# A change to a kernel

A Trainium2 kernel in raw Bass. Each change is traced through the code before it is run; then its result is given, and at the end why.

## The inputs

From the reference program:

~~~python
D_MODEL = 1024
BATCH = 1
SEQ = 256
DEPTH = 2
DEC_BATCH = 8
DEC_SEQ = 1
PAST_LEN = 2048
PAGE_SIZE = 128
MIX_DIM = 2 * D_MODEL
RWKV_DIM = MIX_DIM // 2
RWKV_HEAD = 64
RWKV_HEADS = RWKV_DIM // RWKV_HEAD
DECAY_LORA = 64
AAA_LORA = 64
GATE_LORA = 160
RWKV_PROJ = 3 * RWKV_DIM + DECAY_LORA + AAA_LORA + GATE_LORA
RWKV_GN_EPS = 64e-5
SC_DIM = MIX_DIM // 4
SC_WIDTH = 3
SC_PROJ = 3 * SC_DIM
SSM_DIM = MIX_DIM // 4
SSM_HEADDIM = 64
SSM_HEADS = SSM_DIM // SSM_HEADDIM
SSM_GROUPS = 2
SSM_STATE = 128
SSM_CONV = 4
SSM_CONV_DIM = SSM_DIM + 2 * SSM_GROUPS * SSM_STATE
SSM_PROJ = SSM_DIM + SSM_CONV_DIM + SSM_HEADS
SSD_CHUNK = 128
IN_COLS = RWKV_PROJ + SC_PROJ + SSM_PROJ
D_FF = 2816
NORM_EPS = 1e-6
kernel_name = 'hymba_rwkv7_shortconv_mamba2_macaron_step'
~~~

The reference program's inputs, by name, type and shape:

~~~text
x_prompt: float32 [1, 256, 1024]
x_sample: float32 [8, 1, 1024]
state_rwkv_shift: float32 [2, 8, 3360]
state_rwkv_wkv: float32 [2, 8, 16, 64, 64]
state_sc_buf: float32 [2, 8, 2, 512]
state_ssm_conv: float32 [2, 8, 3, 1024]
state_ssm: float32 [2, 8, 8, 64, 128]
norm_ffn1: float32 [2, 1024]
ffn1_w_in: float32 [2, 1024, 5632]
ffn1_w_out: float32 [2, 2816, 1024]
norm_mix: float32 [2, 1024]
w_in: float32 [2, 1024, 6440]
rwkv_mu: float32 [2, 3360]
rwkv_w0: float32 [2, 1024]
rwkv_w2: float32 [2, 64, 1024]
rwkv_a0: float32 [2, 1024]
rwkv_a2: float32 [2, 64, 1024]
rwkv_g2: float32 [2, 160, 1024]
rwkv_k_k: float32 [2, 1024]
rwkv_k_a: float32 [2, 1024]
rwkv_r_k: float32 [2, 16, 64]
rwkv_ln_w: float32 [2, 1024]
rwkv_ln_b: float32 [2, 1024]
sc_conv_w: float32 [2, 3, 512]
sc_norm: float32 [2, 512]
ssm_conv_w: float32 [2, 4, 1024]
ssm_conv_b: float32 [2, 1024]
ssm_dt_bias: float32 [2, 8]
ssm_A_log: float32 [2, 8]
ssm_D: float32 [2, 8]
ssm_norm: float32 [2, 512]
w_out: float32 [2, 2048, 1024]
norm_ffn2: float32 [2, 1024]
ffn2_w_in: float32 [2, 1024, 5632]
ffn2_w_out: float32 [2, 2816, 1024]
norm_final: float32 [1024]
~~~

## The kernel

This version passes the check below. Parts that the changes do not touch are left out, as marked.

~~~python
from contextlib import ExitStack
import numpy as np
import concourse.bass as bass
from concourse import mybir
F32 = mybir.dt.float32
F32R = mybir.dt.float32r
ALU = mybir.AluOpType
ACT = mybir.ActivationFunctionType
AX = mybir.AxisListType
P = 128
D = 1024
T = 256
NS = 8
N = T + NS
DEPTH = 2
KT = D // P
FF = 2816
FT = FF // P
HS = 64
RT = 8
# ... lines 21 to 28 left out
C = 64
NCH = T // C
NORM_EPS = 1e-6
GN_EPS = 64e-5
DECAY = float(np.exp(-0.5))
LN_SCALE = 2.0 ** 20
LEVELS = (2, 4, 8, 16, 32)
ROWS_A = (("norm_ffn1", 8), ("norm_mix", 8), ("norm_ffn2", 8), ("rwkv_mu", 27), ("rwkv_w0", 8), ("rwkv_a0", 8),
          ("rwkv_k_k", 8), ("rwkv_k_a", 8), ("rwkv_r_k", 8), ("rwkv_ln_w", 8), ("rwkv_ln_b", 8))
ROWS_B = (("sc_conv_w", 12), ("sc_norm", 4), ("ssm_conv_w", 32), ("ssm_conv_b", 8), ("ssm_norm", 4))
# ... lines 39 to 45 left out
def shape_constants():
    i = np.arange(P)
    same = (i[:, None] // C) == (i[None, :] // C)
    parts = {}
    parts["ident"] = np.eye(P)
    parts["mean"] = np.full((P, P), 1.0 / D)
# ... lines 52 to 58 stand in the diff
    parts["levels"] = np.concatenate([level(b).T for b in LEVELS], 1) * 1.0
    t = np.arange(T)
    parts["neg"] = np.concatenate([np.where(t[None, :] >= i[:, None], 0.0, -1e30),
                                   np.where(i[None, :] >= i[:, None], 0.0, -1e30)], 1)
    one = np.zeros((P, 8, P))
    pair = np.zeros((P, 4, P))
# ... lines 65 to 69 left out
    parts["scan"] = np.tile((np.arange(C + 1) > 0) * 1.0, NCH)[None, :].repeat(P, 0)
# ... lines 71 to 85 left out
    def s(self, name):
        if name not in self.named:
            self.named[name] = self.sem(name)
        return self.named[name]
    def sb(self, name, shape, dt=F32):
        return self.ctx.enter_context(self.nc.sbuf_tensor(f"{self.tag}_{name}", shape, dt))
# ... lines 92 to 95 left out
                def _(pool):
                    for s in self.sems:
                        pool.sem_clear(s)
# ... lines 99 to 109 left out
        self.used = st.sem("half_used")
# ... lines 111 to 123 left out
        for (k, c0, w), src in self.pieces[p]:
# ... lines 125 to 131 left out
        p, _, w, k = self.halves[n]
# ... lines 133 to 139 left out
        _, _, w, k = self.halves[n]
# ... lines 141 to 144 left out
        _, _, w, k = self.halves[n]
# ... lines 146 to 153 left out
class Env:
    def const(self, name):
        at, n = CONST_WHERE[name]
        return self.cst[:, at:at + n]
# ... lines 158 to 204 left out
        for it in range(FT // 2):
# ... lines 206 to 226 left out
            def _(sp):
                for p in range(len(pieces)):
                    ws.load(sp, p)
            @block.gpsimd
            def _(pool):
                for n in range(0, OUT, 2):
                    ws.split_lo(pool, n)
# ... lines 234 to 308 left out
def load_stage(nc, env, d):
    with Stage(nc, "load") as st:
        xp = st.sb("x_rows", [P, 2, D])
        xs = st.sb("x_sample_rows", [NS, D])
        cst_in, rows_in, turned = st.sem("cst_in"), st.sem("rows_in"), st.sem("x_turned")
# ... lines 314 to 316 left out
            def _(sp):
                sp.dma_start(env.cst[:], d["cst"]).then_inc(cst_in, 16)
                sp.dma_start(xp[:], d["x_prompt"][0].rearrange("(a p) f -> p a f", p=P)).then_inc(rows_in, 16)
                sp.dma_start(xs[:], d["x_sample"].rearrange("b a f -> (b a) f")).then_inc(rows_in, 16)
            @block.gpsimd
            def _(pool):
                for i, v in enumerate((NORM_EPS, GN_EPS, 1.0)):
                    pool.memset(env.eps[:, i:i + 1], v).then_inc(eps_set, 1)
            @block.tensor
            def _(pe):
                pe.wait_ge(cst_in, 16)
                pe.wait_ge(rows_in, 32)
                for k in range(KT):
                    for a in range(2):
                        pe.transpose(env.ps[:, k, a * P:(a + 1) * P], xp[:, a, k * P:(k + 1) * P], env.const("ident"))
                    pe.transpose(env.ps[:, k, T:N], xs[:, k * P:(k + 1) * P],
                                 env.const("ident")[0:NS, 0:NS]).then_inc(turned, 1)
            @block.vector
            def _(dve):
                for k in range(KT):
                    dve.wait_ge(turned, k + 1)
                    dve.tensor_copy(env.x[:, k], env.ps[:, k, 0:N]).then_inc(copied, 1)
def vector_stage(nc, env, layer, d):
    with Stage(nc, "vec") as st:
        rows = st.sb("vector_rows", [P, 2, P])
# ... lines 342 to 345 left out
        turned, copied, derived = st.sem("rows_turned"), st.sem("cols_copied"), st.sem("cols_derived")
        a_done = st.sem("ssm_a_done")
        loads = []
        for which, group in ((0, ROWS_A), (1, ROWS_B)):
            for name, n in group:
                src = d[name][layer]
                at = COL[name] - which * P
                if name in ("rwkv_r_k", "sc_conv_w", "ssm_conv_w"):
                    src = src.rearrange("a b -> (a b)")
# ... lines 355 to 364 left out
        ps = env.ps
        nb = sum(n for _, n in ROWS_B)
        with nc.Block() as block:
            @block.gpsimd
            def _(pool):
                pool.memset(rows[:], 0.0).then_inc(zeroed, 1)
                pool.memset(shift[:, RWKV_PROJ:XT * P], 0.0).then_inc(zeroed, 1)
            @block.sync
            def _(sp):
                sp.wait_ge(zeroed, 2)
                for dst, src in loads[0::2]:
                    sp.dma_start(dst, src).then_inc(landed, 16)
            @block.scalar
            def _(act):
                act.wait_ge(zeroed, 2)
                for dst, src in loads[1::2]:
                    act.dma_start(dst, src).then_inc(landed, 16)
                act.wait_ge(landed, 16 * len(loads))
                act.activation(env.heads[:, 3:4], env.heads[:, 1:2], ACT.Exp).then_inc(a_done, 1)
            @block.tensor
            def _(pe):
                ident = env.const("ident")
# ... lines 387 to 400 left out
            def _(dve):
                dve.wait_ge(turned, 1)
                dve.tensor_copy(env.cols[:, 0:P + nb], ps[:, 0, 0:P + nb]).then_inc(copied, 1)
                dve.tensor_copy(env.shift[:], ps[:, 1, 0:XT * NS].rearrange("p (m b) -> p m b", b=NS)).then_inc(copied, 1)
                dve.tensor_copy(env.scb[:], ps[:, 2, 0:64].rearrange("p (m j) -> p m j", m=ST)).then_inc(copied, 1)
                dve.tensor_copy(env.conv[:], ps[:, 3, 0:192].rearrange("p (m j) -> p m j", m=8)).then_inc(copied, 1)
                dve.tensor_copy(env.dcol[:], ps[:, 4, 0:4]).then_inc(copied, 1)
                dve.wait_ge(copied, 5)
                dve.tensor_scalar(env.omu[:], env.col("rwkv_mu", 0, XT), -1.0, 1.0, ALU.mult, ALU.add).then_inc(derived, 1)
                dve.tensor_scalar(env.oka[:], env.col("rwkv_k_a", 0, RT), -1.0, 1.0, ALU.mult, ALU.add).then_inc(derived, 1)
                dve.wait_ge(a_done, 1)
                dve.tensor_scalar(env.heads[:, 4:5], env.heads[:, 3:4], -1.0, None, ALU.mult).then_inc(derived, 1)
def final_stage(nc, env, d):
    with Stage(nc, "fin") as st:
        sq, rt, rs = st.sb("fin_sq", [P, KT, N]), st.sb("fin_root", [P, N]), st.sb("fin_rs", [P, N])
        rows, gain = st.sb("gain_rows", [KT, P]), st.sb("gain_cols", [P, KT])
# ... lines 417 to 419 left out
        turned, copied, stored = st.sem("y_turned"), st.sem("y_copied"), st.sem("y_stored")
        ps = env.ps
        with nc.Block() as block:
            @block.sync
            def _(sp):
                sp.dma_start(rows[:], d["norm_final"].rearrange("(r f) -> r f", f=P)).then_inc(gain_in, 16)
                sp.wait_ge(copied, KT)
                sp.dma_start(d["y_prompt"][0].rearrange("(a p) f -> p a f", p=P), yp[:]).then_inc(stored, 16)
                sp.dma_start(d["y_sample"].rearrange("b a f -> (b a) f"), ys[:]).then_inc(stored, 16)
                sp.wait_ge(stored, 32)
            @block.scalar
            def _(act):
                act.activation(sq[:], env.x[:], ACT.Square).then_inc(squared, 1)
                act.wait_ge(summed, 1)
                act.activation(rt[:], ps[:, 6, 0:N], ACT.Sqrt, bias=env.eps[:, 0:1]).then_inc(rooted, 1)
            @block.tensor
            def _(pe):
                ident = env.const("ident")
# ... lines 438 to 466 left out
def projection_stage(nc, env, mix, layer, d):
    with Stage(nc, "proj") as st:
        w = d["w_in"][layer].rearrange("(k p) c -> p k c", p=P)
        pieces, halves, tiles = [], [], []
        def add(c0, widths, kinds):
# ... lines 472 to 479 left out
        for m in range(0, 24, 2):
            c0 = RWKV_PROJ + m * P
            kind = "sc" if m < 12 else ("z" if m < 16 else "xbc")
# ... lines 483 to 492 left out
        ps = env.ps
        with nc.Block() as block:
            @block.sync
            def _(sp):
                for p in range(len(pieces)):
                    ws.load(sp, p)
            @block.gpsimd
            def _(pool):
                pool.memset(prev[:, :, 0:1], 0.0).then_inc(zeroed, 1)
                pool.memset(mix.xs[:, XT - 1], 0.0).then_inc(zeroed, 1)
                pool.memset(mix.last[:, XT - 1], 0.0).then_inc(zeroed, 1)
                pool.memset(mix.xbc[:, :, 0:3], 0.0).then_inc(zeroed, 1)
                for n in range(0, H, 2):
                    ws.split_lo(pool, n)
            @block.scalar
            def _(act):
# ... lines 509 to 514 left out
                for n, (kind, m) in enumerate(tiles):
                    ws.split_hi(act, n + 4)
                    act.wait_ge(ws.used, n + 1)
                    bank, r = ps[:, n % 4, 0:N], halves[n][2]
                    if kind == "rwkv":
# ... lines 520 to 523 left out
                        act.activation(mix.xs[0:r, m], bank[0:r], ACT.Copy,
                                       scale=env.omu[0:r, m:m + 1]).then_inc(act_read, 1)
# ... lines 526 to 553 left out
            def _(pe):
                pe_mean(pe)
                pe_ready(pe)
                for n in range(H):
                    if n >= 4:
                        pe.wait_ge(act_read, n - 3)
                    ws.product(pe, n, ps[0:halves[n][2], n % 4, 0:N], h_hi, h_lo)
# ... lines 561 to 576 left out
def short_mixers_stage(nc, env, mix, layer, d):
    with Stage(nc, "ssm") as st:
        s, ps = st.s, env.ps
        ident, ones, mean = env.const("ident"), env.const("ones"), env.const("mean")
# ... lines 581 to 587 left out
        one_row, cum = st.sb("one_row", [8, T]), st.sb("cum", [8, T])
# ... lines 589 to 595 left out
        outer = st.sb("outer", [P, NS, P])
        diag = st.sb("diag", [P, NS, P])
# ... lines 598 to 605 left out
        with nc.Block() as block:
# ... lines 607 to 628 left out
            def _(pool):
                pool.memset(u[:, :, 0:2], 0.0).then_inc(s("u_zero"), 1)
                pool.memset(one_row[:], 1.0).then_inc(s("one_row"), 1)
                pool.wait_ge(s("spread_in"), 1)
                pool.wait_ge(s("state_in"), 64)
                for m in range(4):
                    dec = spread[:, m, 0:NS].unsqueeze(2).to_broadcast([P, NS, P])
                    pool.tensor_tensor(hst[:, m], hst[:, m], dec, ALU.mult).then_inc(s("hst_decayed"), 1)
            @block.scalar
            def _(act):
# ... lines 639 to 665 left out
                for g in range(2):
                    act.wait_ge(s("ssm_ms"), g + 1)
                    act.wait_ge(s("sc_inv"), 1)
                    act.activation(root[:, g], ps[:, 4 + g, 0:N], ACT.Sqrt, bias=env.eps[:, 0:1],
                                   scale=D / 256).then_inc(s("ssm_root"), 1)
# ... lines 671 to 674 left out
            def _(dve):
# ... lines 676 to 733 left out
                for v in range(4):
                    g, bc = v // 2, v % 2
# ... lines 736 to 818 left out
            def _(pe):
# ... lines 820 to 835 left out
                def row(h):
                    if h >= 2:
                        pe.wait_ge(s("row_read"), h - 1)
                        pe.wait_ge(s("seg_done"), 2 * (h - 1))
                    pe.matmul(ps[:, 7 if h % 2 else 0, 0:T], row8[0:8, h * P:(h + 1) * P], cum[:], start=True,
                              stop=True).then_inc(s("row_ps"), 1)
# ... lines 842 to 919 left out
            def _(sp):
                for p in range(len(pieces)):
                    ws.load(sp, p)
            @block.gpsimd
            def _(pool):
                for n in range(0, len(halves), 2):
                    ws.split_lo(pool, n)
            @block.scalar
            def _(act):
                for n in range(len(halves)):
                    ws.split_hi(act, n)
                    if n < 4:
                        act.activation(yr_hi[:, 2 * n:2 * n + 2], mix.xs[:, 2 * n:2 * n + 2], ACT.Copy).then_inc(y_hi_done, 1)
# ... lines 933 to 947 left out
            def _(pe):
                for n in range(len(halves)):
                    c, second, off = n // 4, n // 2 % 2, n % 2
                    mt = 2 * c + off
                    if mt >= 4 and not second:
                        pe.wait_ge(x_added, mt - 3)
                    if n == 2:
                        pe.wait_ge(y_hi_done, 4)
                        pe.wait_ge(y_lo_done, 4)
                    ws.product(pe, n, env.ps[:, mt % 4, 0:N], (mix.ys_hi, yr_hi)[second], (mix.ys_lo, yr_lo)[second],
                               start=not second, stop=second == 1)
# ... lines 959 to 961 left out
    mix = Mix()
# ... lines 963 to 965 left out
        mix.xs = make(ctx, "xs", [P, XT, N])
        mix.last = make(ctx, "last_rows", [P, XT, 9])
        mix.ys_hi = make(ctx, "y_short_hi", [P, MT - RT, N], F32R)
        mix.ys_lo = make(ctx, "y_short_lo", [P, MT - RT, N], F32R)
# ... lines 970 to 982 left out
        mix.kkn = make("kk_normed", [P, RT, N])
        mix.nb = make("minus_b", [P, RT, N])
        mix.cum = make("cum_decay", [P, RT, NCH, C + 1])
        mix.sws = make("decay_gate_sample", [P, RT, NS])
        mix.g = make("gate", [P, RT, N])
        mix.bonus = make("bonus", [P, RT, N])
# ... lines 989 to 991 left out
def rwkv_prepare(nc, env, mix, layer, d):
    with Stage(nc, "rprep") as st:
        s, ps = st.s, env.ps
# ... lines 995 to 1001 left out
        head = env.const("head")
        with nc.Block() as block:
            @block.sync
            def _(sp):
                sp.dma_start(wa2[0:64, :], d["rwkv_w2"][layer]).then_inc(s("lora_in"), 16)
                sp.dma_start(wa2[64:P, :], d["rwkv_a2"][layer]).then_inc(s("lora_in"), 16)
                sp.dma_start(g2[:], d["rwkv_g2"][layer][0:P]).then_inc(s("lora_in"), 16)
                sp.dma_start(g2b[:], d["rwkv_g2"][layer][P:160]).then_inc(s("lora_in"), 16)
            @block.gpsimd
            def _(pool):
                pool.memset(gates[:, :, :, 0:1], 0.0).then_inc(s("gates_zero"), 1)
                pool.memset(lnb[:], 0.5 * float(np.log(LN_SCALE))).then_inc(s("ln_bias"), 1)
# ... lines 1014 to 1038 left out
            def _(pe):
                pe.wait_ge(s("lora_in"), 64)
                pe.wait_ge(s("lr_done"), 3)
                for p in range(RT):
# ... lines 1043 to 1046 left out
                    pe.matmul(w_ps, wa2[0:64, c], mix.xs[0:64, 24], start=True, stop=True).then_inc(s("lora_ps"), 1)
                    pe.matmul(a_ps, wa2[64:P, c], mix.xs[64:P, 24], start=True, stop=True).then_inc(s("lora_ps"), 1)
                    pe.matmul(g_ps, g2[:, c], mix.xs[:, 25], start=True, stop=False)
                    pe.matmul(g_ps, g2b[:, c], mix.xs[0:32, 26], start=False, stop=True).then_inc(s("lora_ps"), 1)
                pe.wait_ge(s("kk_sq"), 1)
                for p in range(RT):
                    if p >= 2:
                        pe.wait_ge(s("norm_max"), p - 1)
                    pe.matmul(ps[:, 6 + p % 2, 0:N], head, sq[:, p], start=True, stop=True).then_inc(s("norm_ps"), 1)
                pe.wait_ge(s("norm_max"), RT)
                for p in range(RT):
# ... lines 1058 to 1060 left out
                    pe.matmul(ps[:, 6 + p % 2, 0:N], head, rk[:, p % 2], start=True, stop=True).then_inc(s("bonus_ps"), 1)
            @block.vector
            def _(dve):
# ... lines 1064 to 1069 left out
                for p in range(RT):
                    dve.tensor_tensor_scan(mix.cum[:, p].rearrange("p c t -> p (c t)"), env.const("scan"),
                                           gates[:, p].rearrange("p c t -> p (c t)"), 0.0, ALU.mult,
                                           ALU.add).then_inc(s("cum_done"), 1)
                dve.wait_ge(s("lora_read"), 3 * RT)
                for p in range(RT):
                    if p >= 2:
                        dve.wait_ge(s("k_done"), p - 1)
                    dve.tensor_scalar(fac[:, p % 2], mix.nb[:, p], env.col("rwkv_k_a", p), env.oka[:, p:p + 1],
                                      ALU.mult, ALU.add).then_inc(s("fac_done"), 1)
# ... lines 1080 to 1087 left out
                    if p:
                        dve.wait_ge(s("bonus_ps"), p)
                        dve.tensor_tensor(mix.bonus[:, p - 1], v[:, p - 1], ps[:, 6 + (p - 1) % 2, 0:N],
                                          ALU.mult).then_inc(s("bonus_done"), 1)
                dve.wait_ge(s("bonus_ps"), RT)
                dve.tensor_tensor(mix.bonus[:, RT - 1], v[:, RT - 1], ps[:, 6 + (RT - 1) % 2, 0:N],
                                  ALU.mult).then_inc(s("bonus_done"), 1)
                dve.wait_ge(s("norm_inv"), 1)
                dve.tensor_tensor(mix.kkn[:], mix.kkn[:], nrm[:], ALU.mult).then_inc(s("kkn_done"), 1)
                dve.wait_ge(s("kkn_done"), 1)
# ... lines 1098 to 1170 stand in the diff
                    act.activation(dst.rearrange("p a c f -> p (a c f)"), ps[:, TB, 0:w], ACT.Copy).then_inc(s("tok_in"), 1)
                def t1_copy(p, i):
                    n = LV * p + i
                    act.wait_ge(s("t1_ps"), n + 1)
                    if n:
                        act.wait_ge(s("ut_ps"), n)
                    act.activation(t1[:].rearrange("p q t -> p (q t)"), ps[:, T1B, :], ACT.Copy).then_inc(s("t1_in"), 1)
                def x_copy(p):
                    act.wait_ge(s("x_ps"), p + 1)
                    act.activation(x[:, p % 2].rearrange("p q t -> p (q t)"), ps[:, T1B, :], ACT.Copy).then_inc(s("x_in"), 1)
                def rhs_copy(p, c):
                    w, n = half[c % 2], 4 * p + c
                    act.wait_ge(s("rhs_ps"), n + 1)
                    act.activation(rhs[w], ps[w, SB, 0:P], ACT.Copy).then_inc(s("rhs_in"), 1)
                def sa_copy(p, c):
                    w, n = half[c % 2], 4 * p + c
                    act.wait_ge(s("sa_ps"), n + 1)
                    act.activation(sa[w, p % 2, c // 2], ps[w, TB, 0:P], ACT.Copy).then_inc(s("sa_in"), 1)
                def state_copy(p, c):
# ... lines 1190 to 1192 left out
                    if p and c == 0:
                        act.wait_ge(s("fin_ps"), p)
# ... lines 1195 to 1207 stand in the diff
                        if 0 <= l < RT and i:
                            t1_copy(l, i)
                        if c >= 0 and i:
                            state_copy(c, i - 1)
                        if c >= 0 and i < NCH:
# ... lines 1213 to 1215 left out
                        if g < RT and i == LV - 1:
                            tokens(g, 0)
                            tokens(g, 1)
                        if c >= 0 and i < NCH:
                            sa_copy(c, i)
                        if i == 1 and g + 1 < RT:
                            decays(g + 1)
                    if c >= 0:
# ... lines 1224 to 1229 stand in the diff
                    dve.wait_ge(s("g_ps"), 4 * p + j + 1)
                    if p >= 3 and j == 0:
                        dve.wait_ge(s("y_ps"), p - 2)
                    dve.tensor_tensor(gm[:, p % 3, j].rearrange("p (a k) t -> p a (k t)", a=2),
                                      ps[:, GB + j % 2, :].rearrange("p (a t) -> p a t", a=2),
                                      cau[:].unsqueeze(1).to_broadcast([P, 2, 2 * P]), ALU.mult).then_inc(s("masked"), 1)
                def start(p):
                    dve.wait_ge(s("first_done"), p + 1)
                    dve.tensor_tensor(xt[:, p % 3], xt[:, p % 3], ident.unsqueeze(1).to_broadcast([P, 4, P]),
                                      ALU.add).then_inc(s("start"), 1)
                def update(p, i):
                    four = lambda b: ps[:, b, :].rearrange("p (q t) -> p q t", q=4)
                    if i < LV - 1:
                        dve.wait_ge(s("u_ps"), (LV - 1) * p + i + 1)
                        if i:
                            dve.wait_ge(s("x_up"), (LV - 1) * p + i)
                        else:
                            dve.wait_ge(s("x_in"), p + 1)
                        dve.tensor_tensor(x[:, p % 2], x[:, p % 2], four(UB), ALU.add).then_inc(s("x_up"), 1)
                    dve.wait_ge(s("ut_ps"), LV * p + i + 1)
# ... lines 1250 to 1255 stand in the diff
                        if g < RT and i < 4:
# ... lines 1257 to 1262 stand in the diff
                        dve.wait_ge(s("y_ps"), c + 1)
                        dve.tensor_copy(r[:, c, 0:T], ps[:, YB, 0:T]).then_inc(s("y_in"), 1)
            @block.tensor
            def _(pe):
                def turn(p, part):
                    if part:
# ... lines 1269 to 1275 stand in the diff
                            mm = pe.transpose(ps[:, TB, at:at + P], x0[:, cp * P:(cp + 1) * P], ident)
                    mm.then_inc(s("tok_ps"), 1)
                def gram(p, j):
                    h, cp, bank = half[j // 2], j % 2, GB + j % 2
                    c, n = slice(cp * P, cp * P + P), 4 * p + j
                    if n >= 2:
# ... lines 1282 to 1289 stand in the diff
                    if p:
                        pe.wait_ge(s("t1_in"), LV * p)
                    for q in range(4):
                        mm = pe.transpose(ps[:, T1B, q * P:(q + 1) * P], xt[:, p % 3, q], ident)
                    mm.then_inc(s("x_ps"), 1)
                def level_t1(p, i):
                    n = LV * p + i
                    pe.wait_ge(s("lev_done"), n + 1)
                    if i:
                        pe.wait_ge(s("x_up"), (LV - 1) * p + i)
                        pe.wait_ge(s("t1_in"), n)
# ... lines 1301 to 1307 stand in the diff
                    pe.wait_ge(s("t1_in"), n + 1)
                    if n:
                        pe.wait_ge(s("xt_up"), n)
                    if i < LV - 1:
                        for q in range(4):
                            mm = pe.matmul(ps[:, UB, q * P:(q + 1) * P], xt[:, p % 3, q], t1[:, q], start=True, stop=True)
# ... lines 1314 to 1317 left out
                def chunk_rhs(p, c):
                    cp, w, n = c // 2, half[c % 2], 4 * p + c
                    if c == 0:
                        pe.wait_ge(s("xt_up"), LV * (p + 1))
                        pe.wait_ge(s("tok_in"), 2 * p + 2)
                        if p:
                            pe.wait_ge(s("fin_in"), 2 * p)
                    else:
                        pe.wait_ge(s("st_in"), 2 * n)
# ... lines 1327 to 1344 left out
                def chunk_sa(p, c):
# ... lines 1346 to 1354 left out
                    mm.then_inc(s("sa_ps"), 1)
                def chunk_state(p, c):
# ... lines 1357 to 1359 left out
                    pe.matmul(ps[:, SB, 0:P], tok[w, p % 3, 1, cp], tok[w, p % 3, 2, cp], start=c == 0, stop=False)
                    pe.wait_ge(s("sa_in"), n + 1)
                    pe.matmul(ps[:, SB, 0:P], tok[w, p % 3, 0, cp], sa[w, p % 2, cp], start=False,
                              stop=True).then_inc(s("st_ps"), 1)
                    if c % 2:
                        for h in range(2):
                            f = half[h]
                            mm = pe.matmul(ps[f, YB, cp * P:cp * P + P], sa[:, p % 2, cp, f], gm[:, p % 3, 2 * h + cp, 1],
# ... lines 1368 to 1373 stand in the diff
                        if 0 <= l < RT and i:
                            level_t1(l, i)
# ... lines 1376 to 1379 left out
                        if c >= 0 and i < NCH:
# ... lines 1381 to 1389 left out
                        if g < RT and i == LV - 1:
                            turn(g, 1)
                    if c >= 0:
                        pe.wait_ge(s("st_in"), 8 * (c + 1))
                        pe.transpose(ps[:, SB, 0:P], s0[:], ident).then_inc(s("fin_ps"), 1)
                    if g < RT:
                        turn_x(g)
# ... lines 1397 to 1426 stand in the diff
                    act.wait_ge(s("var_ps"), m + 1)
                    act.activation(sq[:, m], ps[:, m % 4, 0:N], ACT.Ln, bias=env.eps[:, 1:2], scale=1.0 / HS).then_inc(s("var_ln"), 1)
                act.wait_ge(s("var_ln"), RT)
# ... lines 1430 to 1444 stand in the diff
                pe.wait_ge(s("dev_sq"), 1)
                for m in range(RT):
                    if m >= 4:
                        pe.wait_ge(s("var_ln"), m - 3)
# ... lines 1449 to 1504 stand in the diff
                                             op0=ALU.mult, op1=ALU.add).then_inc(s("dev_done"), 1)
                dve.wait_ge(s("rstd"), 1)
                dve.tensor_tensor(dev[:], dev[:], sq[:], ALU.mult).then_inc(s("normed"), 1)
                dve.wait_ge(s("normed"), 1)
                for m in range(RT):
# ... lines 1510 to 1516 stand in the diff
    "y_prompt": (1, T, D), "y_sample": (NS, 1, D),
    "p_shift": (DEPTH, 1, RWKV_PROJ), "p_wkv": (DEPTH, 1, 16, HS, HS), "p_sc": (DEPTH, 1, 2, SC),
    "p_conv": (DEPTH, 1, 3, D), "p_ssm": (DEPTH, 1, 8, HS, P),
    "s_shift": (DEPTH, NS, RWKV_PROJ), "s_wkv": (DEPTH, NS, 16, HS, HS), "s_sc": (DEPTH, NS, 2, SC),
    "s_conv": (DEPTH, NS, 3, D), "s_ssm": (DEPTH, NS, 8, HS, P),
}
def trunk(nc, d, stages=("ffn1", "mix", "ffn2")):
    with ExitStack() as ctx:
        def sb(name, shape, dt=F32):
            return ctx.enter_context(nc.sbuf_tensor(name, shape, dt))
        env = Env()
        env.cst = sb("cst", [P, sum(n for _, n in CONST_WHERE.values())])
        env.x = sb("x", [P, KT, N])
        env.eps = sb("eps", [P, 3])
        env.cols = sb("cols", [P, NCOLS])
        env.omu = sb("one_minus_mu", [P, XT])
        env.oka = sb("one_minus_ka", [P, RT])
        env.shift = sb("shift_state", [P, XT, NS])
        env.scb = sb("sc_state", [P, ST, 2 * NS])
        env.conv = sb("conv_state", [P, 8, 3 * NS])
# ... lines 1537 to 1542 stand in the diff
            if "ffn1" in stages:
                ffn_stage(nc, env, layer, "ffn1", "norm_ffn1", d["ffn1_w_in"], d["ffn1_w_out"])
# ... lines 1545 to 1566 left out
~~~

## The check

Each version is built for the chip and then run in the instruction-level simulator with its race detector on. The run must end, and the outputs must be finite and agree with the reference within bounds. A version can fail by a data race, a semaphore race, a deadlock, NaN or inf, wrong values, a read of memory that it has not written, or a refusal by the build. The simulator fills memory that was never written with NaN and refuses most reads of bytes that still belong to an earlier tile.

## Change 1, to the kernel above

~~~diff
--- before.py
+++ after.py
@@ -52,7 +52,6 @@
     parts["ones"] = np.ones((P, P))
     parts["head"] = same * 1.0
     parts["cau2"] = np.concatenate([same & (i[:, None] < i[None, :]), same & (i[:, None] <= i[None, :])], 1) * 1.0
-    parts["eye64"] = np.concatenate([np.eye(C), np.eye(C)], 0)
     def level(b):
         return ((i[:, None] // (2 * b)) == (i[None, :] // (2 * b))) & (i[:, None] % (2 * b) >= b) & (i[None, :] % (2 * b) < b)
     parts["first"] = level(1).T * 1.0
@@ -1098,73 +1097,131 @@
                 dve.scalar_tensor_tensor(out=mix.nb[:], in0=mix.kkn[:], scalar=-1.0, in1=mix.nb[:], op0=ALU.mult,
                                          op1=ALU.mult).then_inc(s("nb_done"), 1)
 def rwkv_pairs(nc, env, mix, layer, d):
-    LV = len(LEVELS)
+    LV, V = len(LEVELS), 5
+    KK, DEC, MB, KEY, REC = range(V)
     with Stage(nc, "pair") as st:
         s, ps = st.s, env.ps
-        pq = st.sb("decays", [P, 4, 2, NCH, C + 1])
+        pq = st.sb("decays", [P, 2, 2, NCH, C + 1])
         ar = st.sb("a_r", [P, 4, 2, T])
-        bk = st.sb("b_k", [P, 4, 2, T])
+        bk = st.sb("b_k", [P, 2, 2, T])
+        cend = st.sb("chunk_decay", [P, RT, NCH])
         tok = st.sb("tok", [P, 3, 3, 2, P])
         gm = st.sb("products", [P, 3, 4, 4, P])
-        lev = st.sb("n_levels", [P, LV, 4, P])
+        lev = st.sb("n_levels", [P, 2, 4, P])
         x = st.sb("inverse", [P, 2, 4, P])
         xt = st.sb("inverse_t", [P, 3, 4, P])
         t1 = st.sb("n_x", [P, 4, P])
         rhs = st.sb("rhs", [P, P])
         sa = st.sb("sa", [P, 2, 2, P])
         s0 = st.sb("state", [P, P])
-        fin = st.sb("final_state", [P, RT, C])
+        fin = st.sb("final_state", [P, 2, C])
+        vecs = st.sb("sample_vecs", [P, RT, V, NS])
+        rows = st.sb("sample_rows", [P, V, NS, HS])
+        state = st.sb("sample_wkv", [P, 2, NS, HS])
+        prod, outer = st.sb("prod", [P, NS, HS]), st.sb("outer", [P, 2, NS, HS])
+        sav = st.sb("sample_sa", [P, NS])
         r, k, v = mix.xs[:, 0:8], mix.xs[:, 8:16], mix.xs[:, 16:24]
         ident, cau = env.const("ident"), env.const("cau2")
         first, levels = env.const("first"), env.const("levels")
         half = (slice(0, C), slice(C, P))
+        sin = d["state_rwkv_wkv"][layer].rearrange("b (m h) i j -> m (h i) b j", h=2)
+        sout = d["s_wkv"][layer].rearrange("b (m h) i j -> m (h i) b j", h=2)
+        fout = d["p_wkv"][layer, 0].rearrange("(m h) i j -> m (h i) j", h=2)
+        STEPS = 8
+        def load_row(e, m, n):
+            for h in range(2):
+                e.dma_start(rows[half[h], n].rearrange("p b j -> p (b j)"),
+                            d["row_scratch"][n, 2 * m + h].rearrange("b j -> (b j)").unsqueeze(0).to_broadcast([C, NS * HS])
+                            ).then_inc(s(f"row{n}_in"), 16)
         T1B, UB, GB, YB, TB, SB = 0, 1, 3, 5, 6, 7
         with nc.Block() as block:
             @block.sync
             def _(sp):
-                sp.wait_ge(s("fin_in"), 2 * RT)
-                sp.dma_start(d["p_wkv"][layer, 0].rearrange("(m h) i j -> (h i) m j", h=2), fin[:]).then_inc(s("stored"), 16)
-                sp.wait_ge(s("stored"), 16)
+                row_mem = d["row_scratch"]
+                sp.wait_ge(s("turned"), 2)
+                flat = rows[:].rearrange("p v b j -> p (v b j)")
+                for n in range(V):
+                    sp.dma_start(row_mem[n].rearrange("f b j -> b f j"),
+                                 flat[n * NS:(n + 1) * NS, 0:D].rearrange("b (f j) -> b f j", j=HS)).then_inc(s("scratch"), 16)
+                sp.wait_ge(s("scratch"), 16 * V)
+                for n in range(V):
+                    load_row(sp, 0, n)
+                for m in range(2):
+                    sp.dma_start(state[:, m], sin[m]).then_inc(s("state_in"), 16)
+                for m in range(RT):
+                    for n, used in ((KK, 1), (DEC, 3), (MB, 4), (KEY, 0), (REC, 7)):
+                        if n == KEY:
+                            sp.wait_ge(s("key_row_used"), m + 1)
+                        else:
+                            sp.wait_ge(s("step"), STEPS * m + used)
+                        if m + 1 < RT:
+                            load_row(sp, m + 1, n)
+                        if n == KEY:
+                            sp.wait_ge(s("step"), STEPS * m + 6)
+                            sp.dma_start(sout[m], state[:, m % 2]).then_inc(s("stored"), 16)
+                    if m + 2 < RT:
+                        sp.wait_ge(s("stored"), 16 * (m + 1))
+                        sp.dma_start(state[:, m % 2], sin[m + 2]).then_inc(s("state_in"), 16)
+                sp.wait_ge(s("stored"), 16 * RT)
             @block.gpsimd
             def _(pool):
+                pool.tensor_copy(vecs[:, :, KK], mix.kkn[:, :, T:N]).then_inc(s("vecs"), 1)
+                pool.tensor_copy(vecs[:, :, MB], mix.nb[:, :, T:N]).then_inc(s("vecs"), 1)
+                pool.tensor_copy(vecs[:, :, KEY], k[:, :, T:N]).then_inc(s("vecs"), 1)
+                pool.tensor_copy(vecs[:, :, REC], r[:, :, T:N]).then_inc(s("vecs"), 1)
                 def weigh(p):
                     b4 = p % 4
                     pool.wait_ge(s("pq_done"), 2 * p + 2)
                     if p >= 4:
                         pool.wait_ge(s("y_ps"), p - 3)
+                    if p >= 2:
+                        pool.wait_ge(s("tok_ps"), 2 * (p - 1))
                     c4 = lambda a: a.rearrange("p (c t) -> p c t", c=NCH)
-                    dec, inv = pq[:, b4, 0], pq[:, b4, 1, :, 1:C + 1]
+                    dec, inv = pq[:, p % 2, 0], pq[:, p % 2, 1, :, 1:C + 1]
                     for out, x0, x1 in ((ar[:, b4, 0], mix.kkn[:, p, 0:T], dec[:, :, 0:C]),
-                                        (bk[:, b4, 0], mix.nb[:, p, 0:T], inv),
+                                        (bk[:, p % 2, 0], mix.nb[:, p, 0:T], inv),
                                         (ar[:, b4, 1], r[:, p, 0:T], dec[:, :, 1:C + 1]),
-                                        (bk[:, b4, 1], k[:, p, 0:T], inv)):
+                                        (bk[:, p % 2, 1], k[:, p, 0:T], inv)):
                         pool.tensor_tensor(c4(out), c4(x0), x1, ALU.mult).then_inc(s("weighed"), 1)
                 pool.memset(s0[:], 0.0).then_inc(s("zeroed"), 1)
+                def level(p, i):
+                    n = LV * p + i
+                    if n >= 2:
+                        pool.wait_ge(s("t1_ps"), n - 1)
+                    pool.tensor_tensor(lev[:, n % 2], gm[:, p % 3, :, 0],
+                                       levels[:, i * P:(i + 1) * P].unsqueeze(1).to_broadcast([P, 4, P]),
+                                       ALU.mult).then_inc(s("lev_done"), 1)
+                def key_row(m):
+                    pool.wait_ge(s(f"row{KEY}_in"), 32 * (m + 1))
+                    if m:
+                        pool.wait_ge(s("step"), STEPS * (m - 1) + 6)
+                    pool.tensor_tensor(outer[:, 1], rows[:, KEY], v[:, m, T:N].unsqueeze(2).to_broadcast([P, NS, HS]),
+                                       ALU.mult).then_inc(s("key_row_used"), 1)
                 weigh(0)
-                for p in range(RT):
-                    if p + 1 < RT:
-                        weigh(p + 1)
-                    pool.wait_ge(s("masked"), 4 * p + 4)
-                    nt = gm[:, p % 3, :, 0]
-                    def level(i):
-                        if p:
-                            pool.wait_ge(s("t1_ps"), LV * (p - 1) + i + 1)
-                        pool.tensor_tensor(lev[:, i], nt, levels[:, i * P:(i + 1) * P].unsqueeze(1).to_broadcast([P, 4, P]),
-                                           ALU.mult).then_inc(s("lev_done"), 1)
-                    if p >= 3:
-                        pool.wait_ge(s("sa_ps"), 4 * (p - 2))
-                    pool.tensor_tensor(xt[:, p % 3], nt, first[:].unsqueeze(1).to_broadcast([P, 4, P]),
-                                       ALU.mult).then_inc(s("first_done"), 1)
-                    for i in range(LV):
-                        level(i)
+                for g in range(RT + 1):
+                    l = g - 1
+                    if l >= 0:
+                        level(l, 1)
+                    if g + 1 < RT:
+                        weigh(g + 1)
+                    if l >= 0:
+                        key_row(l)
+                        for i in range(2, LV):
+                            level(l, i)
+                    if g < RT:
+                        pool.wait_ge(s("masked"), 4 * g + 4)
+                        if g >= 3:
+                            pool.wait_ge(s("sa_ps"), 4 * (g - 2))
+                        pool.tensor_tensor(xt[:, g % 3], gm[:, g % 3, :, 0], first[:].unsqueeze(1).to_broadcast([P, 4, P]),
+                                           ALU.mult).then_inc(s("first_done"), 1)
+                        level(g, 0)
             @block.scalar
             def _(act):
                 def decays(p):
-                    if p >= 4:
-                        act.wait_ge(s("st_in"), 8 * (p - 3))
-                        act.wait_ge(s("weighed"), 4 * (p - 3))
+                    if p >= 2:
+                        act.wait_ge(s("weighed"), 4 * (p - 1))
                     for i, sign in enumerate((-DECAY, DECAY)):
-                        act.activation(pq[:, p % 4, i], mix.cum[:, p], ACT.Exp, scale=sign).then_inc(s("pq_done"), 1)
+                        act.activation(pq[:, p % 2, i], mix.cum[:, p], ACT.Exp, scale=sign).then_inc(s("pq_done"), 1)
                 def tokens(p, part):
                     act.wait_ge(s("tok_ps"), 2 * p + part + 1)
                     dst, w = (tok[:, p % 3, 0:2], 512) if part == 0 else (tok[:, p % 3, 2:3], T)
@@ -1195,13 +1252,24 @@
                     for h in range(2):
                         q = half[h]
                         act.activation(s0[q, q], ps[q, SB, q], ACT.Copy,
-                                       scale=pq[q, p % 4, 0, c, C:C + 1]).then_inc(s("st_in"), 1)
+                                       scale=cend[q, p, c:c + 1]).then_inc(s("st_in"), 1)
                 def final_copy(p):
                     act.wait_ge(s("fin_ps"), p + 1)
+                    if p >= 2:
+                        act.wait_ge(s("fin_stored"), 16 * (p - 1))
                     for h in range(2):
                         q = half[h]
-                        act.activation(fin[q, p], ps[q, SB, q], ACT.Copy).then_inc(s("fin_in"), 1)
+                        act.activation(fin[q, p % 2], ps[q, SB, q], ACT.Copy).then_inc(s("fin_in"), 1)
+                    act.wait_ge(s("fin_in"), 2 * p + 2)
+                    act.dma_start(fout[p], fin[:, p % 2]).then_inc(s("fin_stored"), 16)
                 decays(0)
+                act.activation(vecs[:, :, DEC], mix.sws[:], ACT.Exp, scale=-DECAY).then_inc(s("vecs"), 1)
+                act.activation(cend[:], mix.cum[:, :, :, C], ACT.Exp, scale=-DECAY).then_inc(s("cend"), 1)
+                act.wait_ge(s("vecs_ps"), 1)
+                for i in range(2):
+                    act.activation(rows[0:V * NS].rearrange("p v b j -> p (v b j)")[:, i * 512:(i + 1) * 512],
+                                   ps[0:V * NS, UB + i, :], ACT.Copy).then_inc(s("turned"), 1)
+                act.wait_ge(s("cend"), 1)
                 for g in range(RT + 2):
                     l, c = g - 1, g - 2
                     for i in range(LV):
@@ -1224,6 +1292,7 @@
                         final_copy(c)
                     if g < RT:
                         x_copy(g)
+                act.wait_ge(s("fin_stored"), 16 * RT)
             @block.vector
             def _(dve):
                 def mask(p, j):
@@ -1250,6 +1319,34 @@
                     if i:
                         dve.wait_ge(s("xt_up"), LV * p + i)
                     dve.tensor_tensor(xt[:, p % 3], xt[:, p % 3], four(UB + 1), ALU.add).then_inc(s("xt_up"), 1)
+                wide = lambda a: a.unsqueeze(2).to_broadcast([P, NS, HS])
+                def step(m, i):
+                    st0, n = state[:, m % 2], STEPS * m + i
+                    if n:
+                        dve.wait_ge(s("step"), n)
+                    if i == 0:
+                        dve.wait_ge(s("state_in"), 16 * (m + 1))
+                        dve.wait_ge(s(f"row{KK}_in"), 32 * (m + 1))
+                        op = dve.tensor_tensor(prod[:], st0, rows[:, KK], ALU.mult)
+                    elif i == 1:
+                        op = dve.tensor_reduce(sav[:], prod[:], AX.X, ALU.add)
+                    elif i == 2:
+                        dve.wait_ge(s(f"row{DEC}_in"), 32 * (m + 1))
+                        op = dve.tensor_tensor(st0, st0, rows[:, DEC], ALU.mult)
+                    elif i == 3:
+                        dve.wait_ge(s(f"row{MB}_in"), 32 * (m + 1))
+                        op = dve.tensor_tensor(outer[:, 0], rows[:, MB], wide(sav[:]), ALU.mult)
+                    elif i == 4:
+                        op = dve.tensor_tensor(st0, st0, outer[:, 0], ALU.add)
+                    elif i == 5:
+                        dve.wait_ge(s("key_row_used"), m + 1)
+                        op = dve.tensor_tensor(st0, st0, outer[:, 1], ALU.add)
+                    elif i == 6:
+                        dve.wait_ge(s(f"row{REC}_in"), 32 * (m + 1))
+                        op = dve.tensor_tensor(prod[:], st0, rows[:, REC], ALU.mult)
+                    else:
+                        op = dve.tensor_reduce(r[:, m, T:N], prod[:], AX.X, ALU.add)
+                    op.then_inc(s("step"), 1)
                 for g in range(RT + 2):
                     l, c = g - 1, g - 2
                     for i in range(LV):
@@ -1257,6 +1354,9 @@
                             mask(g, i)
                         if 0 <= l < RT:
                             update(l, i)
+                            if i:
+                                step(l, 2 * i - 2)
+                                step(l, 2 * i - 1)
                     if g < RT:
                         start(g)
                     if c >= 0:
@@ -1269,7 +1369,7 @@
                         pe.wait_ge(s("tok_in"), 2 * p + 1)
                     elif p >= 2:
                         pe.wait_ge(s("sa_in"), 4 * (p - 1))
-                    src = [bk[:, p % 4, 0], bk[:, p % 4, 1]] if part == 0 else [v[:, p]]
+                    src = [bk[:, p % 2, 0], bk[:, p % 2, 1]] if part == 0 else [v[:, p]]
                     for i, x0 in enumerate(src):
                         for cp in range(2):
                             at = (2 * i + cp) * P
@@ -1282,8 +1382,8 @@
                         pe.wait_ge(s("masked"), n - 1)
                     if j == 0:
                         pe.wait_ge(s("weighed"), 4 * p + 4)
-                    pe.matmul(ps[:, bank, 0:T], bk[h, p % 4, 0, c], ar[h, p % 4, :, c], start=True, stop=True)
-                    pe.matmul(ps[:, bank, T:2 * T], bk[h, p % 4, 1, c], ar[h, p % 4, :, c], start=True,
+                    pe.matmul(ps[:, bank, 0:T], bk[h, p % 2, 0, c], ar[h, p % 4, :, c], start=True, stop=True)
+                    pe.matmul(ps[:, bank, T:2 * T], bk[h, p % 2, 1, c], ar[h, p % 4, :, c], start=True,
                               stop=True).then_inc(s("g_ps"), 1)
                 def turn_x(p):
                     pe.wait_ge(s("start"), p + 1)
@@ -1301,7 +1401,7 @@
                     else:
                         pe.wait_ge(s("x_in"), p + 1)
                     for q in range(4):
-                        mm = pe.matmul(ps[:, T1B, q * P:(q + 1) * P], lev[:, i, q], x[:, p % 2, q], start=True, stop=True)
+                        mm = pe.matmul(ps[:, T1B, q * P:(q + 1) * P], lev[:, n % 2, q], x[:, p % 2, q], start=True, stop=True)
                     mm.then_inc(s("t1_ps"), 1)
                 def level_u(p, i):
                     n = LV * p + i
@@ -1368,6 +1468,12 @@
                                            start=False, stop=c == 3, skip_group_check=True)
                         if c == 3:
                             mm.then_inc(s("y_ps"), 1)
+                pe.wait_ge(s("vecs"), V)
+                for m in range(RT):
+                    mm = pe.transpose(ps[0:V * NS, UB + m // 4, m % 4 * P:m % 4 * P + P],
+                                      vecs[:, m].rearrange("p v b -> p (v b)"), ident)
+                mm.then_inc(s("vecs_ps"), 1)
+                pe.wait_ge(s("turned"), 2)
                 for g in range(RT + 2):
                     l, c = g - 1, g - 2
                     for i in range(LV):
@@ -1397,30 +1503,11 @@
 def rwkv_finish(nc, env, mix, layer, d):
     with Stage(nc, "rfin") as st:
         s, ps = st.s, env.ps
-        state = st.sb("sample_wkv", [P, RT, NS, HS])
-        eye = st.sb("eye64", [P, HS])
-        diag = st.sb("diag", [P, 2, NS, HS])
-        prod, outer = st.sb("prod", [P, NS, HS]), st.sb("outer", [P, NS, HS])
-        sav = st.sb("sample_sa", [P, RT, NS])
-        wdec = st.sb("sample_decay", [P, RT, NS])
         dev, sq = st.sb("deviation", [P, RT, N]), st.sb("dev_sq", [P, RT, N])
-        y, k, v = mix.xs[:, 0:8], mix.xs[:, 8:16], mix.xs[:, 16:24]
-        ident, head = env.const("ident"), env.const("head")
-        sin = d["state_rwkv_wkv"][layer].rearrange("b (m h) i j -> m (h i) b j", h=2)
-        sout = d["s_wkv"][layer].rearrange("b (m h) i j -> m (h i) b j", h=2)
-        V = 5
+        y, head = mix.xs[:, 0:8], env.const("head")
         with nc.Block() as block:
-            @block.sync
-            def _(sp):
-                for m in range(RT):
-                    sp.dma_start(state[:, m], sin[m]).then_inc(s("state_in"), 16)
-                for m in range(RT):
-                    sp.wait_ge(s("state_new"), m + 1)
-                    sp.dma_start(sout[m], state[:, m]).then_inc(s("stored"), 16)
-                sp.wait_ge(s("stored"), 16 * RT)
             @block.scalar
             def _(act):
-                act.activation(wdec[:], mix.sws[:], ACT.Exp, scale=-DECAY).then_inc(s("wdec_done"), 1)
                 act.wait_ge(s("dev_done"), RT)
                 act.activation(sq[:], dev[:], ACT.Square).then_inc(s("dev_sq"), 1)
                 for m in range(RT):
@@ -1430,15 +1517,7 @@
                 act.activation(sq[:], sq[:], ACT.Exp, scale=-0.5).then_inc(s("rstd"), 1)
             @block.tensor
             def _(pe):
-                for n in range(RT * V):
-                    pe.wait_ge(s("diag_done"), n + 1)
-                    if n >= 4:
-                        pe.wait_ge(s("row_used"), n - 3)
-                    pe.matmul(ps[:, n % 4, :], head, diag[:, n % 2].rearrange("p b j -> p (b j)"), start=True,
-                              stop=True).then_inc(s("row_ps"), 1)
-                pe.wait_ge(s("row_used"), RT * V)
                 for m in range(RT):
-                    pe.wait_ge(s("y_ready"), 1)
                     if m >= 4:
                         pe.wait_ge(s("dev_done"), m - 3)
                     pe.matmul(ps[:, 4 + m % 4, 0:N], head, y[:, m], start=True, stop=True).then_inc(s("mean_ps"), 1)
@@ -1449,56 +1528,6 @@
                     pe.matmul(ps[:, m % 4, 0:N], head, sq[:, m], start=True, stop=True).then_inc(s("var_ps"), 1)
             @block.vector
             def _(dve):
-                dve.tensor_tensor(eye[:], ident[:, 0:HS], ident[:, HS:P], ALU.add).then_inc(s("eye"), 1)
-                dve.wait_ge(s("eye"), 1)
-                dve.wait_ge(s("wdec_done"), 1)
-                n = [0]
-                def row_diag(vec):
-                    i = n[0]
-                    if i >= 2:
-                        dve.wait_ge(s("row_ps"), i - 1)
-                    dve.tensor_tensor(diag[:, i % 2], eye[:].unsqueeze(1).to_broadcast([P, NS, HS]),
-                                      vec.unsqueeze(2).to_broadcast([P, NS, HS]), ALU.mult).then_inc(s("diag_done"), 1)
-                    n[0] += 1
-                chain = [0]
-                def step(ins):
-                    chain[0] += 1
-                    ins.then_inc(s("step"), 1)
-                    dve.wait_ge(s("step"), chain[0])
-                def row(i):
-                    return ps[:, i % 4, :].rearrange("p (b j) -> p b j", b=NS)
-                for m in range(RT):
-                    i = V * m
-                    vecs = (mix.kkn[:, m, T:N], wdec[:, m], mix.nb[:, m, T:N], k[:, m, T:N], y[:, m, T:N])
-                    stt = state[:, m]
-                    bc = lambda a: a.unsqueeze(2).to_broadcast([P, NS, HS])
-                    row_diag(vecs[0])
-                    row_diag(vecs[1])
-                    dve.wait_ge(s("row_ps"), i + 1)
-                    if m == 0:
-                        dve.wait_ge(s("state_in"), 16 * RT)
-                    dve.tensor_tensor(prod[:], stt, row(i), ALU.mult).then_inc(s("row_used"), 1)
-                    row_diag(vecs[2])
-                    dve.wait_ge(s("row_used"), i + 1)
-                    step(dve.tensor_reduce(sav[:, m], prod[:], AX.X, ALU.add))
-                    dve.wait_ge(s("row_ps"), i + 2)
-                    dve.tensor_tensor(stt, stt, row(i + 1), ALU.mult).then_inc(s("row_used"), 1)
-                    row_diag(vecs[3])
-                    dve.wait_ge(s("row_ps"), i + 3)
-                    dve.tensor_tensor(outer[:], row(i + 2), bc(sav[:, m]), ALU.mult).then_inc(s("row_used"), 1)
-                    row_diag(vecs[4])
-                    dve.wait_ge(s("row_used"), i + 3)
-                    step(dve.tensor_tensor(stt, stt, outer[:], ALU.add))
-                    dve.wait_ge(s("row_ps"), i + 4)
-                    dve.tensor_tensor(outer[:], row(i + 3), bc(v[:, m, T:N]), ALU.mult).then_inc(s("row_used"), 1)
-                    dve.wait_ge(s("row_used"), i + 4)
-                    dve.tensor_tensor(stt, stt, outer[:], ALU.add).then_inc(s("state_new"), 1)
-                    dve.wait_ge(s("state_new"), m + 1)
-                    dve.wait_ge(s("row_ps"), i + 5)
-                    dve.tensor_tensor(prod[:], stt, row(i + 4), ALU.mult).then_inc(s("row_used"), 1)
-                    dve.wait_ge(s("row_used"), i + 5)
-                    step(dve.tensor_reduce(sav[:, m], prod[:], AX.X, ALU.add))
-                dve.tensor_copy(y[:, :, T:N], sav[:]).then_inc(s("y_ready"), 1)
                 for m in range(RT):
                     dve.wait_ge(s("mean_ps"), m + 1)
                     dve.scalar_tensor_tensor(out=dev[:, m], in0=ps[:, 4 + m % 4, 0:N], scalar=-1.0 / HS, in1=y[:, m],
@@ -1510,7 +1539,8 @@
                     dve.tensor_scalar(dev[:, m], dev[:, m], env.col("rwkv_ln_w", m), env.col("rwkv_ln_b", m), ALU.mult,
                                       ALU.add).then_inc(s("affine"), 1)
                 dve.wait_ge(s("affine"), RT)
-                step(dve.tensor_tensor(dev[:], dev[:], mix.bonus[:], ALU.add))
+                dve.tensor_tensor(dev[:], dev[:], mix.bonus[:], ALU.add).then_inc(s("with_bonus"), 1)
+                dve.wait_ge(s("with_bonus"), 1)
                 for m in range(RT):
                     dve.tensor_tensor(y[:, m], dev[:, m], mix.g[:, m], ALU.mult).then_inc(s("y_out"), 1)
 OUTS = {
@@ -1537,6 +1567,7 @@
         env.heads = sb("ssm_heads", [8, 5])
         env.dcol = sb("ssm_d", [P, 4])
         env.ps = ctx.enter_context(nc.psum_tensor("ps", [P, 8, 512], F32))
+        d["row_scratch"] = nc.dram_tensor("row_scratch", (5, 16, NS, HS), F32, kind="Internal").ap()
         load_stage(nc, env, d)
         with nc.Fori(0, DEPTH) as layer:
             vector_stage(nc, env, layer, d)
~~~

### Trace

1. Hunks in order.
- Constant `eye64` dropped.
- `rwkv_pairs`: `pq`, `bk`, `lev`, `fin` shrink to two slots; `cend`, `vecs`, `rows`, `state`, `prod`, `outer`, `sav` are new.
- sync: scratch round trip, row loads, `state_in`, `stored`.
- gpsimd: four `vecs` copies, `level` reordered, `key_row`.
- scalar: `decays`, `cend`, `turned`, and `final_copy` with its own DMA.
- vector: `step`, eight per pair.
- tensor: `p % 2` and `n % 2` indices, eight transposes into banks 1 and 2.
- `rwkv_finish`: sample recurrence removed.
- `trunk`: DRAM `row_scratch` (5,16,8,64).

2. Is anything left without `eye64`? The old finish stage built its eye from `ident` and no printed line asks for `env.const("eye64")`. Some lines are left out; no printed use breaks.

3. Space in the pair stage, bytes per partition. Saved: pq 4160, bk 4096, lev 6144, fin 1536, total 15936. Added: cend 128, vecs 1280, rows 10240, state 4096, prod 2048, outer 4096, sav 32, total 21920. The stage becomes 92128. Visible residents: constants 3716 words = 14864; x 8448; the small env tensors about 2828; the mix tensors 28512 + 972 + 16896 + 16896 + 8320 + 256 + 16896 = 88748. The visible sum is 207016, against about 208 KiB. Some allocations are left out, so the total cannot be fully formed; the printed part fits with about 5,800 bytes spare.

4. Are the sample vectors turned correctly? `vecs[:, m]` is [128, 40]; its transpose fills `ps[0:40, UB + m // 4, ...]`, m = 0..3 in bank 1, 4..7 in bank 2. PE waits `vecs` >= 5, the total of four Pool copies and one scalar Exp. The scalar queue copies both banks to `rows[0:40]`, 1024 words, and PE waits `turned` >= 2 before using UB again. Row (v b), column (m h j) agrees with `flat[n*NS:(n+1)*NS, 0:D]` and head f = 2m+h. The layout holds.

5. Scratch ordering: five stores, then `sp.wait_ge(s("scratch"), 16 * V)` waits for the full 80. Only afterwards do `load_row` calls read DRAM and overwrite `rows`. Each of the five row semaphores gets two DMAs, 32 in all, and consumers wait 32*(m+1). The next pair of loads for that row starts only after its consumer has finished, so no two generations share a count.

6. Row release counts. Step index 0 reads KK, release 8m+1; index 2 reads DEC, 8m+3; index 3 reads MB, 8m+4; Pool reads KEY, `key_row_used` m+1; index 6 reads REC, 8m+7. For m = 0 these are 1, 3, 4, 1, 7; for m = 7 no loads follow. `sout[m]` is issued after 8m+6, when index 5 has added the last term. The refill of `state[:, m % 2]` follows both 8m+7 and `stored` >= 16*(m+1). At that wait exactly m+1 stores have been issued, so `stored` is unambiguous.

7. Arithmetic: prod = S*kkn, sav = sum, S *= decay, S += nb*sav, S += k*v, output = sum(S*r). That is the removed chain. Each `step` waits for `step` >= n, so every DVE read-after-write is fenced, as the Trainium skill's VectorE page demands. Pool's copy of `r[:, :, T:N]` precedes index 7's overwrite through `vecs`, `turned`, scratch and row loads. `y_in` writes only columns 0:T.

8. Two-slot `pq`: `decays(2)` waits `weighed` >= 4, after weigh(0). The state copy now reads `cend`, written by scalar and fenced by `wait_ge(s("cend"), 1)`. Two-slot `bk`: weigh(2) waits `tok_ps` >= 2, when pair 0 is turned; Pool has also waited `masked` >= 4 for the grams. These close.

9. `lev[:, n % 2]`: n = 2 waits `t1_ps` >= 1, the reader of n = 0; n = 39 waits 38, the reader of 37. For deadlock, Pool at g = 1 does level n = 6 (needs `t1_ps` 5, from pair 0 level 4)? Correction: g = 1 has l = 0, so `level(0, 1)` is n = 1 and waits for nothing. Then weigh(2), key_row(0), n = 2, 3, 4 waiting 1, 2, 3, then first and n = 5 waiting 4. PE runs pair 0's levels in this same g, each needing only `lev_done` n+1. DVE index 5 at i = 3 needs key_row(0), whose own wait is only for the initial loads. At g = 4, KEY for m = 3 was requested after step 8*2+4 at g = 3. No cycle appears in the printed lines.

10. `outer[:, 1]`: key_row(m) waits step 8(m-1)+6, after index 5 read it. Pool operands are all in SBUF, and the new PE transposes read fp32 with `ident`. Legal.

11. `state_in`: does each wait name one DMA? Sync issues, with nothing between, `for m in range(2): sp.dma_start(state[:, m], sin[m]).then_inc(s("state_in"), 16)`. DVE then does `dve.wait_ge(s("state_in"), 16 * (m + 1))`, which is 16 at m = 0, while both loads can be in flight on one semaphore. The DMA page of the Trainium skill says each DMA's 16 come from engines finishing independently, so the second DMA's early increments can fill the count before the first has landed. The row wait that follows concerns later DMAs on the same queue, and queue position does not order completions. Nothing printed closes this.

12. `fin_stored`: at p = 2 the scalar queue waits 16*(2-1) = 16. Stores 0 and 1 have both been issued, total 32, with no wait on `fin_stored` between them. The count 16 can be a mixture, and the copy into `fin[:, 0]` could overwrite bytes store 0 still reads. Same pattern at p = 7: wait 96 with seven stores issued. The last wait, 128, is total and sound.

13. `rwkv_finish`: `y_ready`, `row_used`, `diag_done`, `wdec_done` leave together with their waits. `with_bonus` replaces the last step and is waited. Nothing is orphaned.

14. Weighing: layout, arithmetic, slots and progress hold. Two completion counters admit mixed increments, `state_in` first and `fin_stored` later. The forecast is that the detector objects to the `state_in` wait at 16 as a semaphore race. The doubt is whether it regards DMAs of one queue as finishing in order, in which case the version would probably pass.

Verdict before the run: it fails with a semaphore race (chance of passing: 42 in 100).

### Result

The version failed with a semaphore race.

~~~text
SemaphoreRace: DVE (I-7307) waits for semaphore $242 pair_state_in >= 16, which can be met by SP (I-6392) (incremented it to 16) and also by SP (I-6397) (incremented it to 32): on hardware the wait may pass after either.
~~~

## Trying a fix

Step 11 found this fault: I-7307 is the DVE wait at 16 for m = 0, and SP's I-6392 and I-6397 are the two opening state loads on pair_state_in. Step 12's `fin_stored` has the same slip. Each slot needs its own count, which keeps two transfers in flight.

~~~diff
--- before.py
+++ after.py
@@ -1148,5 +1148,5 @@
                     load_row(sp, 0, n)
                 for m in range(2):
-                    sp.dma_start(state[:, m], sin[m]).then_inc(s("state_in"), 16)
+                    sp.dma_start(state[:, m], sin[m]).then_inc(s(f"state_in{m}"), 16)
                 for m in range(RT):
                     for n, used in ((KK, 1), (DEC, 3), (MB, 4), (KEY, 0), (REC, 7)):
@@ -1162,5 +1162,5 @@
                     if m + 2 < RT:
                         sp.wait_ge(s("stored"), 16 * (m + 1))
-                        sp.dma_start(state[:, m % 2], sin[m + 2]).then_inc(s("state_in"), 16)
+                        sp.dma_start(state[:, m % 2], sin[m + 2]).then_inc(s(f"state_in{m % 2}"), 16)
                 sp.wait_ge(s("stored"), 16 * RT)
             @block.gpsimd
@@ -1257,10 +1257,10 @@
                     act.wait_ge(s("fin_ps"), p + 1)
                     if p >= 2:
-                        act.wait_ge(s("fin_stored"), 16 * (p - 1))
+                        act.wait_ge(s(f"fin_stored{p % 2}"), 16 * (p // 2))
                     for h in range(2):
                         q = half[h]
                         act.activation(fin[q, p % 2], ps[q, SB, q], ACT.Copy).then_inc(s("fin_in"), 1)
                     act.wait_ge(s("fin_in"), 2 * p + 2)
-                    act.dma_start(fout[p], fin[:, p % 2]).then_inc(s("fin_stored"), 16)
+                    act.dma_start(fout[p], fin[:, p % 2]).then_inc(s(f"fin_stored{p % 2}"), 16)
                 decays(0)
                 act.activation(vecs[:, :, DEC], mix.sws[:], ACT.Exp, scale=-DECAY).then_inc(s("vecs"), 1)
@@ -1293,5 +1293,6 @@
                     if g < RT:
                         x_copy(g)
-                act.wait_ge(s("fin_stored"), 16 * RT)
+                for i in range(2):
+                    act.wait_ge(s(f"fin_stored{i}"), 16 * (RT // 2))
             @block.vector
             def _(dve):
@@ -1326,5 +1327,5 @@
                         dve.wait_ge(s("step"), n)
                     if i == 0:
-                        dve.wait_ge(s("state_in"), 16 * (m + 1))
+                        dve.wait_ge(s(f"state_in{m % 2}"), 16 * (m // 2 + 1))
                         dve.wait_ge(s(f"row{KK}_in"), 32 * (m + 1))
                         op = dve.tensor_tensor(prod[:], st0, rows[:, KK], ALU.mult)
~~~

Each slot's semaphore now has one transfer in flight. A state refill follows the `stored` wait, hence the DVE wait on that slot's earlier load; a final store follows the wait for the store two pairs before. Both families reach 64 per layer. Two more semaphores are needed, and no memory. The row, scratch and `stored` counts are total at their waits. The remaining risk is a second fault in the many reordered waits or in left-out lines. Chance of passing: 85 in 100.

The patched version passed the check.

The passing run confirms the per-slot counts for both families together; no run tested the `fin_stored` hunk alone, and the patched version was not run on a chip. The patch cures the fault and gives up neither two-slot buffering nor overlap, at the price of two semaphores. "Each slot needs its own count" holds only for waiting for one load while the other is still in flight: a wait between the two loads, or a wait for their total, would also do. No other printed place needs mending.

## Why change 1 failed

The deciding rule is in the DMA page of the Trainium skill: only the full 16 shows that a DMA landed, and when two DMAs in flight share one semaphore, the second's early engine completions can fill the first's count. An increment that a wait did not count is safe when it is ordered after the wait or after the increments counted; the second load's increments were ordered after neither. The removed finish stage waited for `16 * RT`, the total of all its loads, and `fin` left in one store with its own wait.

The fault is real on a chip: early engine completions of the second load can fill the count, and `prod` is then formed from a partly landed `state[:, 0]`. Such stale reads have been observed on trn2 in another program; this kernel was not run there.

The trace in hindsight. The forecast was right, and step 11 decided it. This statement there is false: "The row wait that follows concerns later DMAs". SP issues the m = 0 `load_row` calls before the two state loads, so they are earlier DMAs. They still give no completion order. Step 9 also misstates the PE waits as "each needing only `lev_done` n+1": `level_t1` also waits for `x_up` and `t1_in` when `i` is not 0, and for `x_in` when it is 0. Those waits closed no cycle, as the run that passed shows.

Step 12's second fault is real by the same rule, though the message does not reach it: at p = 2 the wait is 16 with 32 issued, at p = 7 it is 96 with 112. The patched version lacks it: at p = 2 it waits for 16 on `fin_stored0`, at p = 7 for 48 on `fin_stored1`, each the slot's full issued total.

The result settles step 14's doubt: the checker does not take one queue's DMAs as finishing in order. Step 3 rested partly on left-out allocations.

To carry over. When a change splits a wait for all loads into per-slot waits, check for each wait whether a DMA that it does not count can add to the same semaphore while ordered neither after the wait nor after the increments that the wait counts. If so, the partial count does not show which slot has landed.
